# A change to a kernel

A Trainium2 kernel in raw Bass. Each change is traced through the code before it is run; then its result is given, and at the end why.

## The inputs

From the reference program:

~~~python
D_MODEL = 2048
BATCH = 1
SEQ = 256
DEPTH = 1
DEC_BATCH = 8
DEC_SEQ = 4
PAST_LEN = 256
PAGE_SIZE = 128
GDN_HEADS = 8
GDN_DK = 128
GDN_DV = 128
GDN_CONV = 4
GDN_CHUNK = 64
GDN_QK_W = GDN_HEADS * GDN_DK
GDN_V_W = GDN_HEADS * GDN_DV
DSA_HEADS = 8
DSA_KV_HEADS = 2
DSA_HEAD_DIM = 128
IDX_HEADS = 8
IDX_DIM = 64
IDX_SCALE = IDX_HEADS ** -0.5 * IDX_DIM ** -0.5
DSA_TOPK = 256
Q_BLOCK = 128
ROPE_THETA = 500000.0
ROPE_FRACTION = 4
D_FF = 5632
FFN_CONV = 3
NORM_EPS = 1e-6
kernel_name = "hybrid_gdn_dsa_convffn_decode_step"
~~~

The reference program's inputs, by name, type and shape:

~~~text
x_prompt: float32 [1, 256, 2048]
x_sample: float32 [8, 4, 2048]
c_prompt: float32 [1, 2048]
c_sample: float32 [8, 2048]
cache_k: float32 [1, 20, 128, 2, 128]
cache_v: float32 [1, 20, 128, 2, 128]
cache_idx_k: float32 [1, 20, 128, 64]
page_table: int32 [8, 2]
state_gdn: float32 [1, 8, 8, 128, 128]
state_gdn_conv: float32 [1, 8, 3, 3072]
state_ffn_conv: float32 [1, 8, 2, 11264]
w_ada: float32 [1, 2048, 12288]
b_ada: float32 [1, 12288]
g_norm1: float32 [1, 2048]
w_in: float32 [1, 2048, 10328]
w_gdn_conv: float32 [1, 4, 3072]
a_log: float32 [1, 8]
dt_bias: float32 [1, 8]
g_gdn_norm: float32 [1, 128]
w_gdn_out: float32 [1, 1024, 2048]
w_dsa_out: float32 [1, 1024, 2048]
w_o: float32 [1, 2048, 2048]
g_norm2: float32 [1, 2048]
w_up: float32 [1, 2048, 11264]
w_ffn_conv: float32 [1, 3, 11264]
b_ffn_conv: float32 [1, 11264]
w_down: float32 [1, 5632, 2048]
g_final: float32 [2048]
~~~

## The kernel

This version passes the check below. Parts that the changes do not touch are left out, as marked.

~~~python
from contextlib import ExitStack
import numpy as np
import concourse.bass as bass
from concourse import mybir
P = 128
D_MODEL, SEQ, DB, TS = 2048, 256, 8, 4
PAGE, PAST, NPOOL = 128, 256, 20
H, DK, CONV = 8, 128, 4
QH, KV, HD = 8, 2, 128
IH, ID = 8, 64
D_FF, FCONV = 5632, 3
ROPE_THETA, EPS = 500000.0, 1e-6
NS = DB * TS
N = SEQ + NS
NC = 1 + DB
NCP = NC + NC % 2
KT = D_MODEL // P
KS, CT = 4, 2
SLOT = KS * CT * P
RAW, RAW_I, RAW_M, RAW_A = 8, 6, 5, 4
RING, RING_I, RING_A = 4, 3, 2
# ... lines 22 to 25 left out
HB = 4
# ... lines 27 to 33 left out
V_BADA = 0
V_G1 = V_BADA + 6 * KT
V_G2 = V_G1 + KT
# ... lines 37 to 41 left out
V_ALL = V_GN + 1
# ... lines 43 to 124 left out
def ffn_slots():
    per, up_of = 4 * (KT // KS) + KT // CT, (0, KT // KS, 2 * (KT // KS) + KT // CT, 3 * (KT // KS) + KT // CT)
    out = []
    for first, count in SUPERS:
# ... lines 129 to 192 left out
def decoder_step(nc, A, O):
# ... lines 194 to 197 left out
    with ctx:
# ... lines 199 to 224 left out
        causal_s, sel, eps_c, one_c = cv["causal_s"], cv["sel"], cv["eps"], cv["one"]
        vec = fixed.take("vec", [P, V_ALL])
        ada = fixed.take("ada", [P, 6 * KT, NC])
# ... lines 228 to 232 left out
        h_hi = fixed.take("h_hi", [P, KT, N], f32r)
        h_lo = fixed.take("h_lo", [P, KT, N], f32r)
# ... lines 235 to 316 left out
        hs = Place(ht_at).take("hs", [P, KT, NS])
        np_.at += 4 * HB * N
        hf = np_.take("hf", [P, HB, SEQ])
        amul = np_.take("amul", [P, KT, NC])
# ... lines 321 to 368 left out
        rsq_s = sm.take("rsq_s", [P, 1])
# ... lines 370 to 391 left out
        bank = [ctx.enter_context(nc.psum_tensor(f"bank{i}", [P, 512], f32)) for i in range(8)]
# ... lines 393 to 406 left out
        sq_ready, sq_used, ssq_ready, rs_ready = sem("sq_ready"), sem("sq_used"), sem("ssq_ready"), sem("rs_ready")
        xr_ready = sem("xr_ready")
        h_t, h_hi_ready, h_lo_ready = sem("h_t"), sem("h_hi_ready"), sem("h_lo_ready")
        hs_t, hs_hi, hs_lo = sem("hs_t"), sem("hs_hi"), sem("hs_lo")
# ... lines 411 to 426 left out
        x_done = sem("x_done")
# ... lines 428 to 441 left out
        for first, end, size in ((0, BASE["in"], RAW), (BASE["in"], BASE["ada2"], RAW_I), (BASE["mix"], BASE["go"], RAW_M), (BASE["go"], NSLOTS, RAW)):
# ... lines 443 to 445 left out
        def raw_at(name, j, i=0, per=0):
            s_ = BASE[name] + j
            first, _, size, before = next(t for t in stretches if t[0] <= s_ < t[1])
            return (s_ - first) % size, before[(s_ - first) % size] + (s_ - first) // size + i * (per // size)
        def wait_group(eng, name, g, i=0, per=0):
            if name == "go":
                j, per_j = 2 * g + 1, 2 * per
            elif name[:2] == "dn":
                k = SUPERS[int(name[2])][1]
                j, per_j = k * g + k - 1, k * per
            else:
                j, per_j = 4 * g + 3, 4 * per
            r, use = raw_at(name, j, i, per_j)
            eng.wait_ge(raw_free[r], use + 2)
        def split_at(name, j, i=0, per=0):
            if name == "ada1":
                return SPLIT_BEFORE[j] % RING, SPLIT_BEFORE[j]
            s_ = BASE[name] + j
            cnt = s_ - len(WHOLE) + i * per
            if s_ < BASE["go"]:
                return (s_ - BASE["in"]) % RING_I, cnt
            return (s_ + RING - 1) % RING, cnt
        assert BASE["in"] % RING == 0 and len(WHOLE) % RING == 0 and BASE["go"] % RING == 0 and (BASE["go"] - BASE["in"]) % RING_I == 2
# ... lines 469 to 479 left out
        def _(sp):
            def load(r, use, slot):
                sp.wait_ge(raw_free[r], use + 1)
                sp.dma_start(raw[r].rearrange("p k c -> p (k c)"),
                             A["stream"][ds(slot, 1), :, :].rearrange("s p n -> (s p) n")).then_inc(raw_in[r], 16)
# ... lines 485 to 501 left out
            for n, (first, end, size, before) in enumerate(stretches):
# ... lines 503 to 526 left out
                if n == 3:
                    for j in range(BASE["ffn"] - BASE["go"]):
# ... lines 529 to 533 left out
                loops = (end - first) // size
                with sp.Fori(0, loops) as i:
                    for r in range(size):
                        load(r, i + before[r], i * size + (first + r))
                for r in range(end - first - loops * size):
                    load(r, before[r] + loops, first + loops * size + r)
            for j, at in enumerate(ffn_slots()):
                r, use = raw_at("ffn", j)
# ... lines 542 to 551 left out
        def _(pool):
            for r in range(RAW):
                pool.sem_inc(raw_free[r], 1)
            pool.sem_inc(ring_free, RING)
            pool.sem_inc(sq_used, 2)
            pool.sem_inc(h_lo_ready, HB)
            def lo(name, j, i=0, per=0):
                r, _ = raw_at(name, j, i, per)
# ... lines 560 to 569 stand in the diff
                        lo(name, first + j, i, per)
            pool.wait_ge(c_ready, 1)
            nc.gpsimd.tensor_tensor(cact[:, :, 1, :], c_f[:, :, :], cact[:, :, 0, :].bitcast(f32), ALU.subtract).then_inc(c_ready, 1)
            for j in range(4 * N_IN):
                lo("in", j)
            for j in range(NFILL):
# ... lines 576 to 585 stand in the diff
        def _(act):
            A_ = nc.scalar.activation
            act.sem_inc(conv_used, 2)
            for g_ in range(4):
                act.sem_inc(grp_free[g_], 1)
            act.dma_start(c_f[:, :, :].rearrange("p k n -> p (k n)"), A["c"]).then_inc(c_in, 16)
            act.dma_start(consts[:, 0:CONST_1], A["consts"][:, 0:CONST_1]).then_inc(const_in, 16)
            act.dma_start(vec[:, :], A["vec"]).then_inc(const_in, 16)
            act.dma_start(heads_v[:, :], A["heads_v"]).then_inc(const_in, 16)
            act.dma_start(ptab[:, :], A["ptab"]).then_inc(X["load"], 16)
            def hi(name, j, i=0, per=0):
                r, use = raw_at(name, j, i, per)
                q, cnt = split_at(name, j, i, per)
                act.wait_ge(raw_in[r], use * 16 + 16)
                act.wait_ge(ring_free, cnt + (2 if name == "go" and j in (1, 2) else 1) + {"in": RING - RING_I, "mix": RING - RING_I}.get(name, 0))
                A_(w_hi[q], raw[r], ACT.Copy).then_inc(hi_ready, 1)
# ... lines 602 to 604 left out
            A_(cact[:, :, 0, :], c_f[:, :, :], ACT.Copy).then_inc(c_ready, 1)
            def squares_of(n, i, s_, tile_done=None, before=0):
                if tile_done is not None:
                    act.wait_ge(tile_done, i * 2 + (before + s_ + 1))
                act.wait_ge(sq_used, i * 2 + (n - 1) * KT + s_ + 1)
                A_(sq[:, s_, :], x[:, ds(i * 2 + s_, 1), :].rearrange("p k n -> p (k n)"),
                   ACT.Square).then_inc(sq_ready, 1)
            def rms(n):
                act.wait_ge(ssq_ready, n + 1)
                A_(bank[7][:, 0:N], bank[7][:, 0:N], ACT.Ln, bias=eps_c, scale=1.0 / D_MODEL)
                act.drain()
                A_(bank[7][:, 0:N], bank[7][:, 0:N], ACT.Exp, scale=-0.5).then_inc(rs_ready, 1)
# ... lines 617 to 619 left out
            def round_pair(m):
                act.wait_ge(h_t, m + 1)
                act.wait_ge(xr_ready, m // 2 + 1)
                act.wait_ge(h_lo_ready, 2 * m + 2)
                for k in (2 * m, 2 * m + 1):
                    A_(h_hi[:, k, 0:SEQ], x[:, k, 0:SEQ], ACT.Identity, scale=amul[:, k, 0:1], bias=ada[:, k, 0:1])
                    last = A_(hf[:, k % HB, :], x[:, k, 0:SEQ], ACT.Identity, scale=amul[:, k, 0:1], bias=ada[:, k, 0:1])
                last.then_inc(h_hi_ready, 2)
# ... lines 628 to 642 stand in the diff
                        hi("ada1", 4 * n + s_)
                    if (n, s_) == (0, 2):
                        act.dma_start(x[:, :, :].rearrange("p k n -> p (k n)"), A["x"]).then_inc(x_in, 16)
                    if s_ == 1 and SQUARE_AT <= n < SQUARE_AT + 4:
                        square_quad(n - SQUARE_AT)
# ... lines 648 to 654 left out
            for j in range(RING_I):
                hi("in", j)
            round_pair(KT // CT - 1)
            round_samples(3)
            def hi_in(j):
                if j < 4 * N_IN:
                    hi("in", j)
                elif j < 4 * N_IN + LOOK:
                    hi("mix", j - 4 * N_IN)
# ... lines 664 to 668 left out
            def quad_tiles(s):
                for m, t in enumerate((H, 0, 2 * H)):
                    last = A_(kqv[:, m, :].rearrange("p (h n) -> p h n", h=4), qkv[:, t + 4 * s:t + 4 * s + 4, SEQ:], ACT.Copy)
# ... lines 672 to 676 left out
            def first_norms():
                act.wait_ge(G["ssq"], 4)
                A_(ln_t[:, :, :].rearrange("p m n -> p (m n)"), bank[7][:, 0:2 * NT], ACT.Ln, bias=eps_c)
# ... lines 680 to 683 left out
            def raw_copy(n):
# ... lines 685 to 689 left out
                for _, c in turned_tiles(m)[0]:
                    last = A_(rt[:, c, :], bank[2 * bs + c][:, 0:N], ACT.Copy)
                last.then_inc(X["raw"], 1)
            def v_copy(n):
                bs, _ = grp("in", 2, n)
                wait_group(act, "in", n)
                for c in range(CT):
                    A_(dsa[:, QH + KV + c, :], bank[2 * bs + c][:, 0:N], ACT.Copy)
# ... lines 698 to 708 left out
            def conv_w3(n):
# ... lines 710 to 713 left out
                for c in range(CT):
                    t = g * CT + c
                    A_(cy[:, g % 2, c, 0:SEQ], bank[2 * bs + c][:, 0:SEQ], ACT.Copy,
                       scale=vec[:, t + V_WC + (CONV - 1) * QKV_T:t + V_WC + (CONV - 1) * QKV_T + 1])
                for c in range(CT):
                    t = g * CT + c
                    A_(cpt[:, t, :], bank[2 * bs + c][:, SEQ - CONV + 1:SEQ], ACT.Copy)
                    last = A_(ctl[:, t, :], bank[2 * bs + c][:, N - HI_S:N], ACT.Copy)
# ... lines 722 to 728 left out
            def rows_a():
                act.wait_ge(small_done, 1)
                A_(sm_t[:, 0, :], sm_a[:, :], ACT.Identity, bias=heads_v[:, 1:2])
# ... lines 732 to 738 left out
                A_(sm_a[:, :], sm_a[:, :], ACT.Ln, bias=one_c[0:H, :]).then_inc(row_act, 1)
# ... lines 740 to 750 left out
            def probs(u):
                act.wait_ge(X["m"], u + 1)
                if u < KV:
                    A_(s_s[:, :], s_s[:, :], ACT.Exp, bias=stat[:, 0, 2:3], scale=sc_, accum_out=stat[:, 1, 2:3]).then_inc(X["p"], 1)
                else:
                    A_(s_p[:, 0:P], s_p[:, 0:P], ACT.Exp, bias=stat[:, 0, 0:1], scale=sc_, accum_out=stat[:, 1, 0:1])
                    A_(s_p[:, P:], s_p[:, P:], ACT.Exp, bias=stat[:, 0, 1:2], scale=sc_, accum_out=stat[:, 1, 1:2]).then_inc(X["p"], 1)
            def probs_t(u):
                act.wait_ge(X["pt"], u + 1)
                A_(p_t[:, :, :].rearrange("p c n -> p (c n)"), bank[5][:, 0:3 * P], ACT.Copy).then_inc(X["pts"], 1)
# ... lines 761 to 763 left out
            for n in range(1, N_IN + 1):
# ... lines 765 to 779 left out
                if n == 2:
                    act.wait_ge(X["iwt"], 1)
                    A_(iw_t[:, :, :].rearrange("p c n -> p (c n)"), bank[6][:, 0:2 * IH], ACT.Copy, scale=IDX_SCALE)
                    A_(iwc[:, :], bank[6][:, 2 * IH:2 * IH + 2], ACT.Copy, scale=IDX_SCALE).then_inc(X["iwd"], 1)
# ... lines 784 to 791 left out
                if n == 5:
# ... lines 793 to 795 left out
                    A_(vtok_s[0:NS, :], bank[5][0:NS, 0:KV * HD], ACT.Copy).then_inc(X["vtd"], 1)
# ... lines 797 to 845 left out
            def pair_round(u):
                act.wait_ge(G["og"], u + 1)
                A_(og[:, 2 * u:2 * u + 2, 0:SEQ], z[:, 2 * u:2 * u + 2, 0:SEQ], ACT.Copy).then_inc(G["oh"], 1)
            def pair_act(u, k):
# ... lines 850 to 852 left out
                if k in range(2, 2 + 2 * LV, 2):
# ... lines 854 to 857 left out
                    A_(x_p[:, :, :].rearrange("p c n -> p (c n)"), bank[3][:, :], ACT.Copy).then_inc(G["xs"], 1)
                if k in (16, 19):
                    m = (k - 16) // 3
                    act.wait_ge(G["pe"], g_pe(u, f"u{m}"))
                    A_(u_t[:, :, :].rearrange("p h n -> p (h n)"), bank[6][:, 2 * m * P:2 * (m + 1) * P], ACT.Copy).then_inc(G["us"], 1)
# ... lines 863 to 868 left out
            def quad_act(s, k):
# ... lines 870 to 875 left out
                if k in (2, 4):
                    act.wait_ge(Q["pe"], q_pe(s, f"x{k // 2 - 1}"))
                    A_(x_s[:, :], bank[7][:, 2 * P:3 * P], ACT.Copy).then_inc(Q["xs"], 1)
# ... lines 879 to 890 left out
                if k == 11:
                    act.wait_ge(Q["pe"], q_pe(s, "u"))
                    A_(u_s[:, :], bank[7][:, 0:P], ACT.Copy).then_inc(Q["us"], 1)
                if k == 13:
# ... lines 895 to 897 left out
                    A_(rsq_s[:, :], ssq_s[:, :], ACT.Ln, bias=eps_c, scale=1.0 / DK)
                    act.drain()
                    A_(rsq_s[:, :], rsq_s[:, :], ACT.Exp, scale=-0.5).then_inc(Q["rs"], 1)
# ... lines 901 to 920 left out
            for p in range(NPOS):
# ... lines 922 to 925 left out
                if quad_at(p - 1) and quad_at(p - 1)[1] == QST - 1:
                    s = quad_at(p - 1)[0]
                    act.wait_ge(Q["og"], s + 1)
                    A_(og[:, 4 * s:4 * s + 4, SEQ:], z[:, 4 * s:4 * s + 4, SEQ:], ACT.Copy).then_inc(Q["oh"], 1)
# ... lines 930 to 934 left out
                for j in GAPS[p]:
                    if j + LOOK < NFILL:
                        hi("mix", j + LOOK)
                    if j in D_LAST:
                        gate_tiles(j)
            LA = 4
            act.wait_ge(G["pe"], g_pe(NPAIR - 1, "s2"))
            for j in range(LA):
                hi("go", j)
            act.wait_ge(hist_z, 1)
            act.dma_start(hcx[:, :, 0:HI_F], A["ffn_hist"].rearrange("p (t n) -> p t n", t=2 * FT)).then_inc(hist_in, 16)
            for m in range(KT // CT):
                bs, _ = grp("go", 4, m)
                hi("go", LA + 2 * m)
                hi("go", LA + 2 * m + 1)
                act.wait_ge(mix_part, m + 1)
                for c in range(CT):
                    last = A_(mix[:, CT * m + c, :], bank[2 * bs + c][:, 0:N], ACT.Copy)
                last.then_inc(mix_cast, 1)
                if m % 4 == 3:
                    k0 = m // 4 * (KT // 2)
                    act.dma_start(x[:, k0:k0 + KT // 2, :].rearrange("p k n -> p (k n)"),
                                  A["x"][:, k0 * N:(k0 + KT // 2) * N]).then_inc(x_back[m // 4], 16)
            for j in range(LA, 32):
                hi("wo", j)
# ... lines 960 to 972 stand in the diff
                wait_group(act, name, g, i, per)
                for c in range(CT):
                    A_(y[:, c, 0:SEQ], bank[2 * bs + c][:, 0:SEQ], AC, scale=vec[:, ds(t + (c + V_WF + (FCONV - 1) * 2 * FT), 1)])
                for c in range(CT):
                    A_(fpt[:, ds(t + c, 1), :].rearrange("p k n -> p (k n)"), bank[2 * bs + c][:, SEQ - FCONV + 1:SEQ], AC)
                    last = A_(ftl[:, ds(t + c, 1), :].rearrange("p k n -> p (k n)"), bank[2 * bs + c][:, N - HI_F:N], AC)
                last.then_inc(tap_done, 1)
            def silu_pair(p, t):
                act.wait_ge(y_done, p + 1)
                act.wait_ge(act_done, p + 1)
                for c in range(CT):
                    last = A_(bank[4 + c][:, 0:N], y_g[:, c, :], ACT.Silu, bias=vec[:, ds(t + (c + V_BF), 1)])
# ... lines 985 to 990 left out
            for j in range(LA, 8):
                hi("ffn", j)
            for n, (first, count) in enumerate(SUPERS):
                up = f"up{n}"
                with act.Fori(0, count) as i:
                    for half in range(2):
                        g, j = 2 * half, 8 + 8 * half
                        p, t = i * 2 + (2 * first + half), i * FC + (FC * first + CT * half)
                        taps(up, g, y_g, t, i, 4)
                        hi(up, j, i, 16)
                        hi(up, j + 1, i, 16)
                        silu_pair(p, t)
                        hi(up, j + 2, i, 16)
                        hi(up, j + 3, i, 16)
                        taps(up, g + 1, y_v, t + FT, i, 4)
                        hi(up, j + 4, i, 16)
                        hi(up, j + 5, i, 16)
                        act_round(p, i * FC + CT * half)
                        hi(up, j + 6, i, 16)
                        hi(up, j + 7, i, 16)
                if n < len(SUPERS) - 1:
                    with act.Fori(0, count) as i:
                        for j in range(8, 16):
                            hi(f"dn{n}", j, i, 8)
            act.wait_ge(tap_done, 4 * NCH)
            act.dma_start(O["ffn_tail_s"], ftl[:, :, :].rearrange("p t n -> p (t n)")).then_inc(out_done, 16)
            act.dma_start(O["ffn_tail_p"], fpt[:, :, :].rearrange("p t n -> p (t n)")).then_inc(out_done, 16)
            k = SUPERS[-1][1]
# ... lines 1019 to 1024 stand in the diff
            rms(2)
        @block.vector
        def _(dve):
            V = nc.vector
            T_, S_, STT, CP = V.tensor_tensor, V.tensor_scalar, V.scalar_tensor_tensor, V.tensor_copy
            row = lambda a: a.rearrange("p k n -> p (k n)")
            def ada_rest(j):
# ... lines 1032 to 1034 left out
                T_(rest[r], raw[r], w_hi[q].bitcast(f32), ALU.subtract).then_inc(lo_dve, 1)
# ... lines 1036 to 1038 left out
            def cond_bias(n):
                t = CT * ADA_GROUP[n]
                dve.wait_ge(cond_done, n + 1)
                T_(ada[:, t:t + CT, :], bank[2 * (n % 2) + 1][:, 0:CT * NCP].rearrange("p (c n) -> p c n", c=CT)[:, :, 0:NC],
                   vec[:, V_BADA + t:V_BADA + t + CT].unsqueeze(2).to_broadcast([P, CT, NC]), ALU.add).then_inc(grp_free[n % 2], 1)
                if n % 2:
                    dve.drain()
                    k = t - KT
                    STT(amul[:, k:k + CT, :], ada[:, t:t + CT, :], 1.0, vec[:, V_G1 + k:V_G1 + k + CT].unsqueeze(2).to_broadcast([P, CT, NC]),
                        ALU.add, ALU.mult).then_inc(h_t, 1)
            def scale_x(q):
                xq = x[:, 4 * q:4 * q + 4, :]
                T_(xq, xq, bank[7][:, 0:N].unsqueeze(1).to_broadcast([P, 4, N]), ALU.mult).then_inc(xr_ready, 1)
            def lo_pair(m):
                k = 2 * m
                dve.wait_ge(h_hi_ready, k + 2)
                T_(h_lo[:, k:k + 2, 0:SEQ], hf[:, k % HB:k % HB + 2, :], h_hi[:, k:k + 2, 0:SEQ].bitcast(f32),
                   ALU.subtract).then_inc(h_lo_ready, 2)
            tb4 = lambda a: a.rearrange("p k (t b) -> p k t b", b=DB)
            of_b = lambda a: a.unsqueeze(2).to_broadcast([P, 4, TS, DB])
            def samples(b):
                k = slice(4 * b, 4 * b + 4)
                dve.drain()
                T_(tb4(hs[:, k, :]), tb4(x[:, k, SEQ:]), of_b(amul[:, k, 1:NC]), ALU.mult)
                dve.drain()
                T_(tb4(hs[:, k, :]), tb4(hs[:, k, :]), of_b(ada[:, k, 1:NC]), ALU.add).then_inc(hs_t, 1)
            def lo_samples(b):
                k = slice(4 * b, 4 * b + 4)
                dve.wait_ge(hs_hi, b + 1)
                T_(h_lo[:, k, SEQ:], hs[:, k, :], h_hi[:, k, SEQ:].bitcast(f32), ALU.subtract).then_inc(hs_lo, 1)
            dve.sem_inc(cond_cp, 2)
            for n in range(2 * KT // CT):
                for s_ in range(4):
# ... lines 1072 to 1083 left out
                    if s_ == 3 and XR_AT <= n < XR_AT + 4:
                        if n == XR_AT:
                            dve.wait_ge(rs_ready, 1)
# ... lines 1087 to 1089 left out
            cond_bias(2 * KT // CT - 2)
            cond_copy(2 * KT // CT - 1)
            lo_pair(KT // CT - 2)
            cond_bias(2 * KT // CT - 1)
            samples(3)
# ... lines 1095 to 1119 stand in the diff
                bs, _ = grp("in", 2, n)
                tiles, kind = turned_tiles(m)
                dve.wait_ge(X["raw"], m + 1)
                for t_, c in tiles:
                    T_(t_, bank[2 * bs + c][:, 0:N], rope[:, 2 * kind, :], ALU.mult)
# ... lines 1125 to 1130 left out
            def sin_part(n):
                m = TURNED.index(n)
                tiles, kind = turned_tiles(m)
                dve.wait_ge(X["rot"], m + 1)
                for t_, c in tiles:
                    T_(bank[4 + c][:, 0:N], bank[4 + c][:, 0:N], rope[:, 2 * kind + 1, :], ALU.mult)
                dve.drain()
                for t_, c in tiles:
                    T_(t_, t_, bank[4 + c][:, 0:N], ALU.add)
                dve.drain()
                dve.sem_inc(X["rotd"], 1)
            def rows_part():
                dve.wait_ge(row_act, 1)
                STT(sm_t[:, 1, :], sm_t[:, 0, :], 0.0, sm_a[:, :], ALU.max, ALU.add)
                S_(sm_b[:, :], sm_b[:, :], 1.0, None, ALU.add)
# ... lines 1146 to 1150 left out
                for c in range(2):
                    V.tensor_tensor_scan(rows[:, 0, c * P:(c + 1) * P], sm_t[:, 0, 0:P], sm_t[:, 1, c * P:(c + 1) * P], 0.0,
                                         ALU.mult, ALU.add)
                CP(rows[:, 0, SEQ:SEQ + DB], sm_t[:, 1, SEQ:SEQ + DB])
                for t in range(1, TS):
                    dve.drain()
                    o_ = SEQ + t * DB
                    T_(rows[:, 0, o_:o_ + DB], rows[:, 0, o_ - DB:o_], sm_t[:, 1, o_:o_ + DB], ALU.add)
                dve.drain()
                for c in range(2):
                    S_(rows[:, 3, c * P:(c + 1) * P], rows[:, 0, c * P:(c + 1) * P], rows[:, 0, (c + 1) * P - 1:(c + 1) * P], None, ALU.subtract)
                T_(rows[:, 3, SEQ:].rearrange("p (t b) -> p t b", b=DB), rows[:, 0, SEQ:].rearrange("p (t b) -> p t b", b=DB),
                   rows[:, 0, N - DB:N].unsqueeze(1).to_broadcast([H, TS, DB]), ALU.subtract).then_inc(row_dve, 1)
            def accumulate(m):
# ... lines 1165 to 1170 left out
                else:
                    STT(out_, in_, w_, out_, ALU.mult, ALU.add)
                dve.drain()
                dve.sem_inc(X["acc"], 1)
            def iqm_half(u):
                pr = slice(ID * u, ID * (u + 1))
                mb = maskb[pr, :, :].rearrange("p (q u) n -> p q u n", u=2)[:, :, u, :]
                for same in (1, 0):
                    v_ = u if same else 1 - u
                    src = dsa[pr, 12:12 + IH // 2, SEQ:] if same else iq_sw[pr, :, :]
                    for hg in range(2):
                        out_ = iqm[pr, hg, :, :, :].rearrange("p q (k v) n -> p q k v n", v=2)[:, :, :, v_, :]
                        T_(out_, src[:, 2 * hg:2 * hg + 2, :].unsqueeze(1).to_broadcast([ID, DB // 2, 2, NS]),
                           mb.unsqueeze(2).to_broadcast([ID, DB // 2, 2, NS]), ALU.mult)
# ... lines 1185 to 1199 left out
            def prompt_bias():
# ... lines 1201 to 1207 left out
                S_(bias_p[:, :], wk_p[:, :], BIG, -BIG, ALU.mult, ALU.add)
                dve.drain()
            def sample_bias():
# ... lines 1211 to 1223 left out
                S_(bias_s[:, :], w_, BIG, -BIG, ALU.mult, ALU.add)
# ... lines 1225 to 1453 left out
            def rest_of(j):
# ... lines 1455 to 1457 left out
                T_(rest[r], raw[r], w_hi[q].bitcast(f32), ALU.subtract).then_inc(lo_dve, 1)
# ... lines 1459 to 1461 left out
            def mix_bias(g):
                n0 = 2 * KT // CT + g
                dve.wait_ge(cond_done, n0 + 1)
                T_(ada[:, CT * n0:CT * n0 + CT, :],
                   bank[7][:, TURN_COL:TURN_COL + CT * NCP].rearrange("p (c n) -> p c n", c=CT)[:, :, 0:NC],
                   vec[:, V_BADA + CT * n0:V_BADA + CT * n0 + CT].unsqueeze(2).to_broadcast([P, CT, NC]), ALU.add).then_inc(ada_free, 1)
# ... lines 1468 to 1488 left out
            def pair_lo(u):
                dve.wait_ge(G["oh"], u + 1)
                T_(og[:, H + 2 * u:H + 2 * u + 2, 0:SEQ], z[:, 2 * u:2 * u + 2, 0:SEQ],
                   og[:, 2 * u:2 * u + 2, 0:SEQ].bitcast(f32), ALU.subtract).then_inc(G["ol"], 1)
            ch4 = lambda a: a.rearrange("p (c n) -> p c n", c=4)
            def level_mask(l):
                T_(bt[:, l % 2, :, :], ch4(bank[6][:, :]), lev[:, l, :].unsqueeze(1).to_broadcast([P, 4, P]), ALU.mult).then_inc(G["bt"], 1)
            def pair_dve(u, k):
# ... lines 1497 to 1539 left out
                if k == 18:
                    dve.wait_ge(G["pe"], g_pe(u, "ks"))
# ... lines 1542 to 1563 left out
            def quad_dve(s, k):
                col = lambda m: bank[7][:, m * P:(m + 1) * P]
                if k == 0:
                    dve.wait_ge(Q["pe"], q_pe(s, "kt"))
                    STT(e_s[:, :], col(0), t_q(T_GC, s), cv["neg_s"], ALU.subtract, ALU.min).then_inc(Q["e"], 1)
# ... lines 1569 to 1576 left out
                    T_(bt_s[:, :, :], col(1).unsqueeze(1).to_broadcast([P, 2, P]), lev_s, ALU.mult).then_inc(Q["bt"], 1)
# ... lines 1578 to 1580 left out
                if k == 3:
                    dve.wait_ge(Q["pe"], q_pe(s, "dt0"))
                    tv = tt_s[:, :, :].rearrange("p m n -> p (m n)")
                    T_(tv, tv, bank[7][:, 0:2 * P], ALU.subtract).then_inc(Q["t"], 1)
                if k == 5:
                    dve.wait_ge(Q["pe"], q_pe(s, "dt1"))
                    T_(tt_s[:, 0, :], tt_s[:, 0, :], col(0), ALU.subtract).then_inc(Q["t"], 1)
# ... lines 1588 to 1590 left out
                if k == 10:
                    dve.wait_ge(Q["pe"], q_pe(s, "kt2"))
                    S_(o_s[:, :], col(3), t_q(T_E, s), None, ALU.mult)
                    STT(r_s[:, :], col(2), t_q(T_NE, s), nv_s[:, :], ALU.mult, ALU.add).then_inc(Q["r"], 1)
                if k == 12:
                    dve.wait_ge(Q["pe"], q_pe(s, "oc"))
                    T_(o_s[:, :], o_s[:, :], col(1), ALU.add).then_inc(Q["o"], 1)
                if k == 14:
                    dve.wait_ge(Q["rs"], s + 1)
                    S_(o_s[:, :], o_s[:, :], rsq_s[:, :], t_q(T_C, s), ALU.mult, ALU.mult).then_inc(Q["on"], 1)
                if 13 <= k < 21:
# ... lines 1602 to 1605 left out
                    for b in range(4):
                        sb = st[:, hq % 2, 4 * (m % 2) + b, :]
                        e_at = (4 * s + hq) * DB + 4 * (m % 2) + b
                        last = STT(sb, sb, eend[:, e_at:e_at + 1], col(b), ALU.mult, ALU.add)
                    last.then_inc(Q["up"], 1)
                if k == 21:
                    dve.wait_ge(Q["pe"], q_pe(s, "ot"))
                    zs = z[:, 4 * s:4 * s + 4, SEQ:]
                    STT(zs, col(0).rearrange("p (h n) -> p h n", h=4), vec[:, V_GN:V_GN + 1], zs, ALU.mult, ALU.mult).then_inc(Q["og"], 1)
# ... lines 1615 to 1618 left out
            for p in range(NPOS):
# ... lines 1620 to 1623 left out
                if quad_at(p - 1) and quad_at(p - 1)[1] == QST - 1:
                    s = quad_at(p - 1)[0]
                    dve.wait_ge(Q["oh"], s + 1)
                    T_(og[:, H + 4 * s:H + 4 * s + 4, SEQ:], z[:, 4 * s:4 * s + 4, SEQ:],
                       og[:, 4 * s:4 * s + 4, SEQ:].bitcast(f32), ALU.subtract).then_inc(Q["ol"], 1)
# ... lines 1629 to 1648 left out
            for m in range(KT // CT):
# ... lines 1650 to 1654 left out
                for c in range(CT):
                    last = T_(bank[2 * bs + c][:, 0:N], bank[2 * bs + c][:, 0:N], pd[:, CT * m + c, :], ALU.add)
                last.then_inc(mix_part, 1)
                dve.wait_ge(mix_cast, m + 1)
                for c in range(CT):
                    T_(mix_lo[:, CT * m + c, :], bank[2 * bs + c][:, 0:N], mix[:, CT * m + c, :].bitcast(f32), ALU.subtract)
# ... lines 1661 to 1663 left out
            def residual(bs, t, gate_tile):
                tb = lambda a: a.rearrange("p (t b) -> p t b", b=DB)
                for c in range(CT):
                    xt, gt = row(x[:, ds(t + c, 1), :]), row(ada[:, ds(gate_tile + (t + c), 1), :])
                    STT(xt[:, 0:SEQ], bank[2 * bs + c][:, 0:SEQ], gt[:, 0:1], xt[:, 0:SEQ], ALU.mult, ALU.add)
                for c in range(CT):
                    gt, ps = row(ada[:, ds(gate_tile + (t + c), 1), :]), bank[2 * bs + c][:, SEQ:N]
                    T_(tb(ps), tb(ps), gt[:, 1:NC].unsqueeze(1).to_broadcast([P, TS, DB]), ALU.mult)
                dve.drain()
                for c in range(CT):
                    xt = row(x[:, ds(t + c, 1), :])
                    T_(xt[:, SEQ:], xt[:, SEQ:], bank[2 * bs + c][:, SEQ:N], ALU.add)
                dve.drain()
            dve.wait_ge(hist_in, 16)
            h_old, h_new = hcx[:, :, 0:DB], hcx[:, :, DB:HI_F]
            wf = lambda w_: vec[:, V_WF + w_ * 2 * FT:V_WF + (w_ + 1) * 2 * FT].unsqueeze(2).to_broadcast([P, 2 * FT, DB])
            T_(htmp[:, :, :], h_new, wf(1), ALU.mult)
            T_(h_old, h_old, wf(0), ALU.mult)
# ... lines 1682 to 1687 stand in the diff
                if g % (KT // CT // 2) == 0:
                    dve.wait_ge(x_back[g // (KT // CT // 2)], 16)
                residual(bs, 2 * g, 2 * KT)
                dve.sem_inc(grp_free[bs], 1)
                dve.sem_inc(x_done, 2)
# ... lines 1693 to 1699 stand in the diff
                ps = lambda c: bank[2 * bs + c]
                w_of = lambda c, w_: vec[:, ds(t + (c + V_WF + w_ * 2 * FT), 1)]
                wait_group(dve, name, g, i, per)
                dve.wait_ge(tap_done, n_tap)
                for c in range(CT):
                    STT(y[:, c, SEQ:], ps(c)[:, SEQ:N], w_of(c, 2), row(hcx[:, ds(t + c, 1), :]), ALU.mult, ALU.add)
                for c in range(CT):
                    STT(y[:, c, 1:SEQ], ps(c)[:, 0:SEQ - 1], w_of(c, 1), y[:, c, 1:SEQ], ALU.mult, ALU.add)
                dve.drain()
                for c in range(CT):
                    STT(y[:, c, SEQ + DB:], ps(c)[:, SEQ:N - DB], w_of(c, 1), y[:, c, SEQ + DB:], ALU.mult, ALU.add)
                for c in range(CT):
                    STT(y[:, c, 2:SEQ], ps(c)[:, 0:SEQ - 2], w_of(c, 0), y[:, c, 2:SEQ], ALU.mult, ALU.add)
                dve.drain()
                for c in range(CT):
                    STT(y[:, c, SEQ + 2 * DB:], ps(c)[:, SEQ:N - 2 * DB], w_of(c, 0), y[:, c, SEQ + 2 * DB:], ALU.mult, ALU.add)
                dve.drain()
                dve.sem_inc(grp_free[bs], 1)
            def up_pair(name, half, first, i):
                p, t = i * 2 + (2 * first + half), i * FC + (FC * first + CT * half)
# ... lines 1720 to 1726 left out
                for c in range(CT):
                    last = STT(bank[6 + c][:, 0:N], y_v[:, c, :], vec[:, ds(t + (c + FT + V_BF), 1)], bank[4 + c][:, 0:N], ALU.add, ALU.mult)
# ... lines 1729 to 1731 left out
                for c in range(CT):
                    T_(row(act_lo[:, ds(at + c, 1), :]), bank[6 + c][:, 0:N], row(act_hi[:, ds(at + c, 1), :]).bitcast(f32), ALU.subtract)
                dve.drain()
                dve.sem_inc(act_ready, 1)
            for n, (first, count) in enumerate(SUPERS):
                with dve.Fori(0, count) as i:
                    for half in range(2):
                        up_pair(f"up{n}", half, first, i)
# ... lines 1740 to 1745 left out
            dve.wait_ge(rs_ready, 3)
            with dve.Fori(0, KT // 2) as i:
                for s_ in range(2):
                    k = i * 2 + s_
                    xt = row(x[:, ds(k, 1), :])
                    last = STT(xt, xt, vec[:, ds(k + V_GF, 1)], bank[7][:, 0:N], ALU.mult, ALU.mult)
# ... lines 1752 to 1754 left out
        def _(pe):
# ... lines 1756 to 1759 left out
            def wait_rest(name, j, i, per):
                _, cnt = split_at(name, j, i, per)
# ... lines 1762 to 1769 left out
            def cond_slot(name, out, j, s_, i=0, per=0):
                r, _ = raw_at(name, j, i, per)
                q, n = split_at(name, j, i, per)
# ... lines 1773 to 1776 left out
                wait_rest(name, j, i, per)
# ... lines 1778 to 1793 left out
                cond_slot("ada1", bank[2 * (n % 2)], 4 * n + s_, s_)
            def turn(n):
                bs, cnt = grp("ada1", 2, n)
                pe.wait_ge(cond_cp, n + 3)
                pe.wait_ge(grp_free[bs], cnt + 1)
                for c in range(CT):
# ... lines 1800 to 1810 stand in the diff
                        ins = MM(banks[c][:, 0:N], w_, lo_of(k), start=False, stop=False)
                wait_rest(name, j, i, per)
                for k in range(KS):
                    for c in range(CT):
                        ins = MM(banks[c][:, 0:N], rest[r][:, k, c * P:(c + 1) * P], hi_of(k),
                                 start=False, stop=(last_ and k == KS - 1))
                        if k == 0 and c == 0:
                            ins.then_inc(ring_free, 1)
                ins.then_inc(raw_free[r], 1)
            def group(name, sets, g, j0, nslots, hi_t, lo_t, i=0, per_g=0, per_j=0, norm=None, chunk=None, mixed=False):
                bs, cnt = grp(name, sets, g, i, per_g)
# ... lines 1822 to 1838 stand in the diff
                MM(bank[7][:, 0:N], ones, sq[:, s_ % 2, :], start=(s_ == 0), stop=(s_ == KT - 1)).then_inc(sq_used, 1)
            def norm_end(n):
                pe.wait_ge(sq_used, n * KT + 2)
                pe.sem_inc(ssq_ready, 1)
            def first_sum(k):
                pe.wait_ge(sq_ready, k // 4 + 1)
# ... lines 1845 to 1860 left out
            def rotate(n):
                m = TURNED.index(n)
                tiles, kind = turned_tiles(m)
# ... lines 1864 to 1866 left out
                for _, c in tiles:
# ... lines 1868 to 1877 left out
            def values_t():
# ... lines 1879 to 1883 left out
                for m in range(KV):
                    ins = tr(bank[5][0:NS, m * P:(m + 1) * P], dsa[:, QH + KV + m, SEQ:], P)
                ins.then_inc(X["vt"], 1)
            def index_unit(m):
# ... lines 1888 to 1893 left out
                pr = slice(ID * (h_ % 2), ID * (h_ % 2) + ID)
# ... lines 1895 to 1926 left out
            def unit_turn(u):
                pe.wait_ge(X["p"], u + 1)
                if u < KV:
# ... lines 1930 to 1932 left out
                    ins = tr(bank[5][0:NS, 2 * P:3 * P], pn[:, :], P)
# ... lines 1934 to 2016 left out
            for n in range(N_IN):
                bs, cnt = grp("in", 2, n)
                banks = (bank[2 * bs], bank[2 * bs + 1])
                pe.wait_ge(grp_free[bs], cnt + 1)
                for s_ in range(KT // KS):
                    if n == 0:
                        pe.wait_ge(hs_lo, s_ + 1)
                        pe.wait_ge(h_lo_ready, HB + (s_ + 1) * KS)
                        pe.wait_ge(h_hi_ready, (s_ + 1) * KS)
# ... lines 2026 to 2273 left out
def kernel(**inputs):
    import concourse.bacc as bacc
    from concourse.bass_utils import run_bass_kernel_spmd
    I = {k: np.asarray(v) for k, v in inputs.items()}
# ... lines 2278 to 2343 left out
    kp, ks = split(tokens(o["k"], KV))
# ... lines 2345 to 2356 left out
~~~

## The check

Each version is built for the chip and then run in the instruction-level simulator with its race detector on. The run must end, and the outputs must be finite and agree with the reference within bounds. A version can fail by a data race, a semaphore race, a deadlock, NaN or inf, wrong values, a read of memory that it has not written, or a refusal by the build. The simulator fills memory that was never written with NaN and refuses most reads of bytes that still belong to an earlier tile.

## Change 1, to the kernel above

~~~diff
--- before.py
+++ after.py
@@ -560,10 +560,6 @@
                 q, cnt = split_at(name, j, i, per)
                 pool.wait_ge(hi_ready, cnt + 1)
                 nc.gpsimd.tensor_tensor(rest[r], raw[r], w_hi[q].bitcast(f32), ALU.subtract).then_inc(lo_ready, 1)
-            def h_rest(base):
-                for k in range(KT):
-                    pool.wait_ge(h_hi_ready, base + k + 1)
-                    nc.gpsimd.tensor_tensor(h_lo[:, k, 0:SEQ], hf[:, k % HB, :], h_hi[:, k, 0:SEQ].bitcast(f32), ALU.subtract).then_inc(h_lo_ready, 1)
             def run(name, first, count, per):
                 with pool.Fori(0, count // per) as i:
                     for j in range(per):
@@ -576,10 +572,7 @@
                 if not ON_DVE[j]:
                     lo("mix", j)
             run("go", 0, BASE["ffn"] - BASE["go"], 8)
-            for j in range(RING):
-                lo("ffn", j)
-            h_rest(KT)
-            for j in range(RING, 8):
+            for j in range(8):
                 lo("ffn", j)
             run("ffn", 8, NSLOTS - BASE["ffn"] - 8, 8)
         @block.scalar
@@ -628,15 +621,17 @@
             def round_samples(b):
                 act.wait_ge(hs_t, b + 1)
                 A_(h_hi[:, 4 * b:4 * b + 4, SEQ:], hs[:, 4 * b:4 * b + 4, :], ACT.Copy).then_inc(hs_hi, 1)
-            def h_round(n):
-                shift = 3 * n * KT
-                act.wait_ge(hs_t, 5)
-                A_(h_hi[:, :, SEQ:], hs[:, :, :], ACT.Copy).then_inc(hs_hi, 1)
+            def tiles_round():
                 for k in range(KT):
+                    if k in (0, 4):
+                        act.wait_ge(hs_t, 5 + k // 4)
+                        ks = slice(0, 4) if k == 0 else slice(4, KT)
+                        A_(h_hi[:, ks, SEQ:], hs[:, ks, :], ACT.Copy).then_inc(hs_hi, 1)
                     act.wait_ge(h_t, KT // CT + k + 1)
-                    sh = ada[:, shift + k, 0:1]
-                    A_(h_hi[:, k, 0:SEQ], hf[:, k % HB, :], ACT.Identity, bias=sh)
-                    A_(hf[:, k % HB, :], hf[:, k % HB, :], ACT.Identity, bias=sh).then_inc(h_hi_ready, 1)
+                    A_(h_hi[:, k, 0:SEQ], bank[4 + k % 3][:, 0:SEQ], ACT.Identity,
+                       bias=ada[:, 3 * KT + k, 0:1]).then_inc(h_hi_ready, 1)
+            def early_ln():
+                A_(rsq_s[:, :], eps_c, ACT.Ln, bias=eps_c)
             for n in range(2 * KT // CT):
                 for s_ in range(4):
                     if 4 * n + s_ not in WHOLE:
@@ -960,13 +955,16 @@
                 if j >= 11 and j % 4 == 3:
                     for s_ in range(2):
                         squares_of(1, (j - 11) // 4, s_, x_done)
-            for g in range(6, KT // 2):
-                for s_ in range(2):
-                    squares_of(1, g, s_, x_done)
+            for s_ in range(2):
+                squares_of(1, 6, s_, x_done)
+            early_ln()
+            for j in range(LA - 1):
+                hi("ffn", j)
+            for s_ in range(2):
+                squares_of(1, 7, s_, x_done)
             rms(1)
-            for j in range(LA):
-                hi("ffn", j)
-            h_round(1)
+            hi("ffn", LA - 1)
+            tiles_round()
             AC = ACT.Copy
             def taps(name, g, y, t, i=0, per=0):
                 bs, _ = grp(name, 2, g)
@@ -1019,6 +1017,8 @@
             for m in range(KT // CT):
                 for j in range(8 if m == 0 else 7 + k * m, min(7 + k * m + k, k * KT // CT)):
                     hi("dn2", j)
+                if m == KT // CT - 1:
+                    early_ln()
                 act.wait_ge(down_done, (len(SUPERS) - 1) * (KT // CT) + m + 1)
                 for s_ in range(CT):
                     squares_of(2, m, s_)
@@ -1095,25 +1095,42 @@
             lo_pair(KT // CT - 1)
             lo_samples(3)
             dve.drain()
-            def scale_shift(n, sub):
-                gcol = V_G1 if n == 0 else V_G2
-                g_b = vec[:, gcol:gcol + KT].unsqueeze(2).to_broadcast([P, KT, NC])
-                STT(amul[:, :, :], ada[:, (3 * sub + 1) * KT:(3 * sub + 2) * KT, :], 1.0, g_b, ALU.add, ALU.mult)
-                dve.drain()
-                dve.wait_ge(rs_ready, n + 1)
-                tb_ = lambda a: a.rearrange("p k (t b) -> p k t b", b=DB)
-                of_b = lambda a: a.unsqueeze(2).to_broadcast([P, KT, TS, DB])
-                T_(hs[:, :, :], x[:, :, SEQ:], bank[7][:, SEQ:N].unsqueeze(1).to_broadcast([P, KT, NS]), ALU.mult)
-                dve.drain()
-                T_(tb_(hs[:, :, :]), tb_(hs[:, :, :]), of_b(amul[:, :, 1:NC]), ALU.mult)
-                dve.drain()
-                T_(tb_(hs[:, :, :]), tb_(hs[:, :, :]), of_b(ada[:, 3 * sub * KT:(3 * sub + 1) * KT, 1:NC]), ALU.add).then_inc(hs_t, 1)
+            tb16 = lambda a: a.rearrange("p k (t b) -> p k t b", b=DB)
+            of_b16 = lambda a: a.unsqueeze(2).to_broadcast([P, KT, TS, DB])
+            def second_scale():
+                STT(amul[:, :, :], ada[:, 4 * KT:5 * KT, :], 1.0, vec[:, V_G2:V_G2 + KT].unsqueeze(2).to_broadcast([P, KT, NC]), ALU.add, ALU.mult)
+                dve.drain()
+            def second_samples(ks, count):
+                T_(hs[:, ks, :], hs[:, ks, :], bank[7][:, SEQ:N].unsqueeze(1).to_broadcast([P, count, NS]), ALU.mult)
+                dve.drain()
+                sh = ada[:, 3 * KT + ks.start:3 * KT + ks.stop, 1:NC].unsqueeze(2).to_broadcast([P, count, TS, DB])
+                T_(tb16(hs[:, ks, :]), tb16(hs[:, ks, :]), sh, ALU.add).then_inc(hs_t, 1)
+            def second_lo_samples(ks, n):
+                dve.wait_ge(hs_hi, n)
+                T_(h_lo[:, ks, SEQ:], hs[:, ks, :], h_hi[:, ks, SEQ:].bitcast(f32), ALU.subtract).then_inc(hs_lo, 1)
+            def second_lo(k):
+                dve.wait_ge(h_hi_ready, KT + k + 1)
+                STT(h_lo[:, k, 0:SEQ], bank[4 + k % 3][:, 0:SEQ], ada[:, 3 * KT + k, 0:1], h_hi[:, k, 0:SEQ].bitcast(f32),
+                    ALU.add, ALU.subtract).then_inc(h_lo_ready, 1)
+            def second_norm():
+                ka, kb = slice(0, 4), slice(4, KT)
+                T_(tb16(hs[:, :, :]), tb16(x[:, :, SEQ:]), of_b16(amul[:, :, 1:NC]), ALU.mult)
+                dve.drain()
+                dve.wait_ge(rs_ready, 2)
+                second_samples(ka, 4)
                 for k in range(KT):
-                    dve.wait_ge(h_lo_ready, n * KT + k + 1)
-                    STT(hf[:, k % HB, :], x[:, k, 0:SEQ], amul[:, k, 0:1], bank[7][:, 0:SEQ], ALU.mult, ALU.mult).then_inc(h_t, 1)
+                    if k >= 2:
+                        second_lo(k - 2)
+                    if k >= 3:
+                        dve.wait_ge(h_lo_ready, KT + HB + k - 2)
+                    STT(bank[4 + k % 3][:, 0:SEQ], x[:, k, 0:SEQ], amul[:, k, 0:1], bank[7][:, 0:SEQ], ALU.mult, ALU.mult).then_inc(h_t, 1)
                     if k == 1:
-                        dve.wait_ge(hs_hi, 5)
-                        T_(h_lo[:, :, SEQ:], hs[:, :, :], h_hi[:, :, SEQ:].bitcast(f32), ALU.subtract).then_inc(hs_lo, 1)
+                        second_lo_samples(ka, 5)
+                        second_samples(kb, KT - 4)
+                    if k == 3:
+                        second_lo_samples(kb, 6)
+                second_lo(KT - 2)
+                second_lo(KT - 1)
             bc4 = lambda a, s: a.to_broadcast(s)
             def cos_part(n):
                 m = TURNED.index(n)
@@ -1682,6 +1699,7 @@
             dve.drain()
             T_(h_new, h_new, wf(0), ALU.mult)
             T_(h_old, h_old, htmp[:, :, :], ALU.add)
+            second_scale()
             for g in range(KT // CT):
                 bs, _ = grp("wo", 3, g)
                 wait_group(dve, "wo", g)
@@ -1693,7 +1711,7 @@
             dve.sem_inc(act_done, 1)
             dve.sem_inc(sil_done, 1)
             dve.sem_inc(act_hi_done, 1)
-            scale_shift(1, 1)
+            second_norm()
             dve.drain()
             def taps(name, g, y, t, n_tap, i, per):
                 bs, _ = grp(name, 2, g)
@@ -1800,11 +1818,13 @@
                     last = MM(bank[2 * bs + 1][:, c * NCP:(c + 1) * NCP], cond_t[:, c * P:(c + 1) * P],
                               cv["fold"][0:2 * NCP, :], start=True, stop=True)
                 last.then_inc(cond_done, 1)
-            def slot(name, j, hi_of, lo_of, banks, first, last_, i=0, per=0):
+            def slot(name, j, hi_of, lo_of, banks, first, last_, i=0, per=0, tiles=None):
                 r, _ = raw_at(name, j, i, per)
                 q, cnt = split_at(name, j, i, per)
                 pe.wait_ge(hi_ready, cnt + 1)
                 for k in range(KS):
+                    if tiles is not None:
+                        pe.wait_ge(h_lo_ready, tiles + k + 1)
                     for c in range(CT):
                         w_ = w_hi[q][:, k, c * P:(c + 1) * P]
                         MM(banks[c][:, 0:N], w_, hi_of(k), start=(first and k == 0), stop=False)
@@ -1822,17 +1842,14 @@
                 banks = (bank[2 * bs], bank[2 * bs + 1])
                 pe.wait_ge(grp_free[bs], cnt + 1)
                 for s_ in range(nslots):
-                    if norm is not None and s_ == 0:
-                        pe.wait_ge(hs_lo, 5)
-                    if norm is not None:
-                        pe.wait_ge(h_lo_ready, norm * KT + HB + (s_ + 1) * KS)
-                        pe.wait_ge(h_hi_ready, norm * KT + (s_ + 1) * KS)
+                    if norm is not None and s_ < 2:
+                        pe.wait_ge(hs_lo, 5 + s_)
                     if mixed:
                         pe.wait_ge(mix_done, 2 * s_ + 2)
                     if chunk is not None:
                         pe.wait_ge(act_ready, 2 * (chunk + s_) + 2)
                     slot(name, j0 + s_, lambda k: hi_t(s_ * KS + k), lambda k: lo_t(s_ * KS + k), banks,
-                         s_ == 0, s_ == nslots - 1, i, per_j)
+                         s_ == 0, s_ == nslots - 1, i, per_j, None if norm is None else norm * KT + HB + s_ * KS)
             hh, hl = (lambda k: h_hi[:, k, :]), (lambda k: h_lo[:, k, :])
             def norm_part(n, s_):
                 pe.wait_ge(sq_ready, 4 + (n - 1) * KT + s_ + 1)
~~~

### Trace

1. Hunks in order.
 - pool: `h_rest` and its call go; `lo("ffn", 0..7)` runs straight.
 - act: `h_round` becomes `tiles_round` (banks 4-6, `hs`, `h_hi`, `hs_hi`, `h_hi_ready`); `early_ln` is new (`rsq_s`).
 - act: squares 6, `early_ln`, ffn splits 0-2, squares 7, `rms(1)`, split 3, `tiles_round`.
 - act: `early_ln` in the last down group.
 - dve: `scale_shift` becomes `second_scale` (`amul`, before the wo loop) and `second_norm` (`hs`, banks 4-6, `h_lo`, `h_t`, `hs_t`, `hs_lo`, `h_lo_ready`).
 - pe: `slot` waits `h_lo_ready` per tile; `group` waits `hs_lo` 5 and 6.

2. Starting counts. `h_lo_ready`: pool adds HB = 4, and eight `lo_pair` calls add 2 each, giving 20 = KT+HB. `h_hi_ready`: eight `round_pair` calls give 16. `h_t`: odd `cond_bias` calls, n = 1..15, give 8 = KT//CT. `hs_t`, `hs_hi` and `hs_lo` stand at 4 after `samples(3)` and its partners. The new waits use these bases.

3. Does the tile ring close? DVE k=0 writes bank 4, `h_t`=9; ACT waits 8+0+1=9, reads bank 4, `h_hi_ready`=17. DVE k=1 writes bank 5. At k=2, `second_lo(0)` waits 17, reads bank 4 and raises `h_lo_ready` to 21; then bank 6 is written. At k=3, `second_lo(1)` waits 18, the wait `KT + HB + k - 2` = 21 shows `second_lo(0)` complete, and bank 4 is rewritten. ACT's read of tile 0 was finished by the 17. At k=15, `second_lo(13)` runs, the wait is 33 = 20+13 (`second_lo(12)` done), and bank 4 is rewritten; tile 12 also used bank 4. The tail runs lo 14 and 15, ending at 36. Every reuse is covered.

4. Can two engines meet in one bank? While ACT reads tile k-1, DVE reads tile k-2 or writes tile k; three successive tiles are in three banks. `second_lo(k)` waits for ACT on that same tile. Bank 7 is read by DVE only after `rs_ready` 2, which is on ACT's Exp. The collision rule per bank and quadrant, as the Trainium skill's PSUM page gives it, is kept.

5. Are banks 4-6 free at entry? wo groups rotate over three sets, so banks 4 and 5 may hold a wo sum. `residual` consumes all eight on DVE after `wait_group(dve, "wo", g)`, with drains. PE's next groups use two sets, banks 0-3. Bank 6 was last a "go" bank, read by DVE's mix loop, and ACT's cast precedes `mix_cast`, on which DVE waits. Later ACT writes bank 4+c in `silu_pair` after `y_done`, which follows DVE's whole `second_norm`; ACT's own reads come earlier on its queue, with `h_hi_ready` seen by DVE.

6. Sample path. DVE multiplies all of `hs`, drains, waits `rs_ready`, then finishes tiles 0-3: `hs_t`=5. ACT k=0 copies them, `hs_hi`=5, and then takes tile 0. DVE k=1 waits `hs_hi` 5, writes `h_lo`, `hs_lo`=5, then processes tiles 4-15, `hs_t`=6. DVE k=3 issues tile 3 (`h_t`=12) before waiting `hs_hi` 6. ACT needs 12 for tile 3, then at k=4 waits `hs_t` 6 and copies. No cycle: ACT at k=4 copies before waiting `h_t` 13. ACT's read of `hs[:, 0:4]` is disjoint from DVE's write of 4-15. The DVE reads of `hs` for `h_lo` sit behind `hs_hi`, itself behind `hs_t`.

7. Same-engine read after write: the Vector page warns that program order is not enough. `second_samples` has a drain between multiply and add, and the initial multiply is drained. `second_scale` drains after `amul`. `second_lo` reads a bank DVE wrote, but through ACT's `h_hi_ready`, which followed `h_t`. x is drained in `residual`.

8. PE. With norm=1, the base is 16+4+4·s_, so tile t waits 21+t, exactly what `second_lo(t)` posts. Tile 0 waits 21, tile 7 waits 28, tile 15 waits 36. The removed `h_hi_ready` wait is implied, since `second_lo(t)` waited 17+t. Slot 0 reads sample tiles 0-3 behind `hs_lo` 5; slot 1 reads 4-7 behind `hs_lo` 6, which covers 4-15 since that operation takes `slice(4, KT)`. The "rest" matmuls read the same four tiles afterwards.

9. Does the moved ffn splitting block ACT? Split ffn 0 needs the ring entry of wo 28, and ffn 2 that of wo 30. All wo splits were issued by the end of the loop to 32. Squares in that loop reach (31-11)//4 = 5, then 6 is issued before the ffn splits. wo slots 28-31 are group 7, and squares 7 need `x_done` from group 7, so PE's use of squares 14 and 15 comes after those slots. Nothing PE needs to finish group 7 sits behind ffn 0-2. ffn 3 follows `rms(1)` and needs wo 31, also done by then. The split order 0,1,2,3 matches `hi_ready` counts.

10. Pool: `lo("ffn", 4)` now waits `hi_ready` with no interposed `h_rest`. ACT issues `hi("ffn", 4..7)` after `tiles_round`, which needs only DVE. `h_lo_ready` now has DVE as its only second-phase incrementer; the pool's 4 came at the start.

11. Operands. `STT(bank, x, amul, bank[7])` has one PSUM tensor input; `second_lo` has one (the bank), with `h_hi` in SBUF. PSUM writes are fp32 from DVE. Values: ACT gives round(t+shift), DVE gives t+shift minus that, the former split. `sh` takes ada 48..52 and 52..64, counts 4 and 12, matching `hs`.

12. `amul` is written earlier, before the wo loop. Shift and scale tiles 4·KT.. come from `mix_bias` on DVE, with drains between. Could the bytes belong to something live in wo? `amul` follows `hf` in `np_`; the start of `np_` and the places of `mix`, `mix_lo` are in left-out lines. `hs` is also written ahead of `rs_ready`, though after wo group 7 on PE. A neighbour under `ht_at` is not printed either. The printed lines show no overlap.

13. `early_ln` writes `rsq_s`, [P,1], from `eps_c`. Its last DVE reader is quad k=14, ordered before ACT through `Q["og"]`. Whether `sm` bytes are reused in the FFN phase is not printed. The value itself is read by nobody.

14. Weighing: counts, bank reuse, drains and queue orders all close. The riskiest new access is the rewrite of bank 4+k%3, closed by `dve.wait_ge(h_lo_ready, KT + HB + k - 2)` together with `second_lo`'s `h_hi_ready` wait. What remains is unseen aliasing of `amul`, `hs` and `rsq_s`. The forecast is that the version should pass, with a race over reused bytes as the main alternative.

Verdict before the run: it passes the check (chance of passing: 82 in 100).

### Result

The version passed the check. It also gave the right result on a Trainium2 chip.

## Why change 1 passed

A near version failed with a data race:

~~~text
RaceCondition: Single-core race (core 0)
WRITE(bank4) without proper synchronization with prior op READ(bank4) which is DVE instruction #1145, but this WRITE is only synchronized with DVE instructions through #1142.
[cut]
~~~

From that version to this one:

~~~diff
--- before.py
+++ after.py
@@ -1120,4 +1120,8 @@
                 second_samples(ka, 4)
                 for k in range(KT):
+                    if k >= 2:
+                        second_lo(k - 2)
+                    if k >= 3:
+                        dve.wait_ge(h_lo_ready, KT + HB + k - 2)
                     STT(bank[4 + k % 3][:, 0:SEQ], x[:, k, 0:SEQ], amul[:, k, 0:1], bank[7][:, 0:SEQ], ALU.mult, ALU.mult).then_inc(h_t, 1)
                     if k == 1:
@@ -1126,6 +1130,4 @@
                     if k == 3:
                         second_lo_samples(kb, 6)
-                    if k >= 2:
-                        second_lo(k - 2)
                 second_lo(KT - 2)
                 second_lo(KT - 1)
~~~

The tightest place is the three-bank ring `bank[4 + k % 3]`. At k=3 DVE rewrites bank 4, which held tile 0, while `second_lo(0)` reads that bank on the same engine. The Vector page's warning about queue order on DVE concerns a read after a write; this is a write after a read, and here it is the message that shows the checker does not accept queue order alone.

The near version issued `second_lo(k - 2)` after the `STT` and had no wait. The read of tile 0 at the end of k=2 was followed directly by the k=3 write, with nothing showing that the read was complete. The message fits: a WRITE of bank4 after a READ(bank4) by DVE #1145, synchronized only through #1142. The pair is likely the k=3 `STT` and `second_lo(0)`.

The passing version runs `second_lo(k - 2)` first and then `dve.wait_ge(h_lo_ready, KT + HB + k - 2)`. At k=3 that is 21, the value `second_lo(0)` posts on completion. At k=15 it is 33, posted by `second_lo(12)`, the previous reader of bank 4. ACT's read of the old tile is covered too, because `second_lo` waited on `h_hi_ready`. The rule comes from the message and the code.

The trace in hindsight. The forecast was right. Step 3 decided it, naming the wait 21 at k=3 and 33 at k=15, and both recount correctly. Step 12 is false in "Shift and scale tiles 4·KT..": the shift tiles start at 3·KT = 48, and only the scale tiles start at 4·KT = 64. Steps 12 and 13 left open whether `amul`, `hs` and `rsq_s` share bytes with live tensors; those placements are in left-out lines, and the pass in the simulator and the right result on the chip show no fault from them. Step 5 rests partly on unseen lines for the last use of bank 6.

To carry over. When tiles rotate through a few PSUM banks and one engine both reads an old tile and writes its successor, check that a wait which shows the read of the tile last held in that bank complete, or an explicit drain, stands between that read and the write; that engine's queue order is not enough for the checker.
